# A change to a kernel

A Trainium2 kernel in raw Bass. Each change is traced through the code before it is run; then its result is given, and at the end why.

## The inputs

From the reference program:

~~~python
D_MODEL = 1024
BATCH = 1
SEQ = 512
DEPTH = 2
DEC_BATCH = 8
DEC_SEQ = 1
PAST_LEN = 256
PAGE_SIZE = 128
N_EVEN = (DEPTH + 1) // 2
N_ODD = DEPTH // 2
D_MIX = D_MODEL
H_A = 4
DV_A = D_MIX // 2 // H_A
DK_A = DV_A // 2
GLA_RANK = 16
GLA_TAU = 16.0
H_B = 4
DK_B = D_MIX // 2 // H_B
DV_B = DK_B
CONV_W = 4
H_C = 8
HD_C = D_MIX // 2 // H_C
D_RNN = D_MIX // 2
H_D = 8
BD_D = D_RNN // H_D
RG_C = 8.0
D_FF = ((8 * D_MODEL // 3 + 255) // 256) * 256
CHUNK = 64
Q_BLOCK = 128
EPS = 1e-6
EVEN_SIZES = (H_A * DK_A, H_A * DK_A, H_A * DV_A, H_A * DV_A, GLA_RANK, 3 * H_B * DK_B, H_B * DV_B, H_B, H_B)
ODD_SIZES = (H_C * HD_C, H_C * HD_C, H_C * HD_C, D_RNN, D_RNN)
D_IN_EVEN = sum(EVEN_SIZES)
D_IN_ODD = sum(ODD_SIZES)
kernel_name = 'hybrid_gla_gdn_stickbreak_rglru_macaron_step'
~~~

The reference program's inputs, by name, type and shape:

~~~text
x_prompt: float32 [1, 512, 1024]
x_sample: float32 [8, 1, 1024]
state_gla: float32 [1, 8, 4, 64, 128]
state_gdn: float32 [1, 8, 4, 128, 128]
state_gdn_conv: float32 [1, 8, 3, 1536]
cache_sb_k: float32 [1, 20, 128, 8, 64]
cache_sb_v: float32 [1, 20, 128, 8, 64]
state_rg_h: float32 [1, 8, 512]
state_rg_conv: float32 [1, 8, 3, 512]
page_table: int32 [8, 2]
ln_ffn: float32 [2, 2, 1024]
ffn_w_gate: float32 [2, 2, 1024, 2816]
ffn_w_up: float32 [2, 2, 1024, 2816]
ffn_w_down: float32 [2, 2, 2816, 1024]
ln_mix_e: float32 [1, 1024]
w_in_e: float32 [1, 1024, 3608]
gla_w_gate: float32 [1, 16, 256]
gla_b_gate: float32 [1, 256]
gla_onorm: float32 [1, 128]
gdn_conv_w: float32 [1, 4, 1536]
gdn_a_log: float32 [1, 4]
gdn_dt_bias: float32 [1, 4]
gdn_onorm: float32 [1, 128]
w_out_e: float32 [1, 1024, 1024]
ln_mix_o: float32 [1, 1024]
w_in_o: float32 [1, 1024, 2560]
sb_bias: float32 [1, 8]
rg_conv_w: float32 [1, 4, 512]
rg_conv_b: float32 [1, 512]
rg_w_a: float32 [1, 8, 64, 64]
rg_b_a: float32 [1, 512]
rg_w_x: float32 [1, 8, 64, 64]
rg_b_x: float32 [1, 512]
rg_lambda: float32 [1, 512]
w_out_o: float32 [1, 1024, 1024]
ln_final: float32 [1024]
~~~

## The kernel

This version passes the check below. Parts that the changes do not touch are left out, as marked.

~~~python
from contextlib import ExitStack
import concourse.bass as bass
from concourse import mybir
F32 = mybir.dt.float32
F32R = mybir.dt.float32r
BF16 = mybir.dt.bfloat16
I32 = mybir.dt.int32
ACT = mybir.ActivationFunctionType
ALU = mybir.AluOpType
AX = mybir.AxisListType
P = 128
EPS = 1e-6
# ... lines 13 to 28 left out
def build_step(nc, i, o):
# ... lines 30 to 112 left out
    with ctx:
# ... lines 114 to 130 left out
        PS = ctx.enter_context(nc.psum_tensor("PS", [P, 8, 512], F32))
# ... lines 132 to 150 left out
        xrow = sb("xrow", [P, NB, DM], F32, st)
        xsrow = sb("xsrow", [TS, DM], F32, st)
        prow_f = sb("prow_f", [NF, P], F32, st)
        prow_a = sb("prow_a", [NA - NF, P], F32, st)
        prow_b = sb("prow_b", [NPRM - NA, P], F32, st)
        hrow_g = sb("hrow_g", [TS * (CW - 1), QKV * P], F32, st)
        hrow_r = sb("hrow_r", [TS * (CW - 1), KR * P], F32, st)
        hrow_0 = sb("hrow_0", [TS, KR * P], F32, st)
        st.close()
        st = ExitStack()
        yrow = sb("yrow", [P, NB, DM], F32, st)
        ysrow = sb("ysrow", [TS, DM], F32, st)
        st.close()
        BQ, BK, BV = 0, HB, 2 * HB
        AQ, AK, AV, AR, BZ = QKV, QKV + HP, QKV + 2 * HP, QKV + 2 * HP + HA, QKV + 2 * HP + 2 * HA
        st = ExitStack()
        oE = sb("oE", [P, E_TILES, TOK], F32R, st)
        st.close()
        st = ExitStack()
        prE = sb("prE", [P, E_TILES, TOK], F32, st)
        gla_at = ExitStack()
        eA = sb("eA", [P, HP, P], F32, gla_at)
        qgA = sb("qgA", [P, HP, P], F32, gla_at)
        kdA = sb("kdA", [P, HP, P], F32, gla_at)
        dkA = sb("dkA", [P, HP, P], F32, gla_at)
        vtA = sb("vtA", [P, HA, P], F32, gla_at)
        attT = sb("attT", [P, 2, HP, P], F32, gla_at)
        gla_at.close()
        stA_s = sb("stA_s", [P, TS, HP, DV], F32, st)
        kdtA = sb("kdtA", [P, HP, P], F32, st)
        egA = sb("egA", [P, HP, TS], F32, st)
        stB_s = sb("stB_s", [P, TS, HB, DV], F32, st)
        small = sb("small", [96, TOK], F32, st)
        wgate = sb("wgate", [RANK, HP * P], F32, st)
        gdnp = sb("gdnp", [36, 4], F32, st)
        mask_at = ExitStack()
        masks = sb("masks", [P, 6, P], F32, mask_at)
        mask_at.close()
        blocks = sb("blocks", [P, 7, C], F32, st)
        relB = sb("relB", [P, HB, P], F32, st)
        colGB = sb("colGB", [P, NB, 96], F32, st)
        stA = sb("stA", [P, HP, DV], F32, st)
        stB = sb("stB", [P, HB, DV], F32, st)
        tailE = sb("tailE", [P, QKV, TAIL], F32, st)
        kqd_at = ExitStack()
        kqd = sb("kqd", [P, HB * TS, 2 * HB * TS], F32, kqd_at)
        kqd_at.close()
        T1 = sb("T1", [P, NB, HB, C], F32, kqd_at)
        kvS = sb("kvS", [P, 4, DV], F32, kqd_at)
        kqd_at.close()
        dq = sb("dq", [P, HP, 4, P], F32, st)
        raw_at = ExitStack()
        rawE = sb("rawE", [P, 2, CW - 1 + TOK], F32, raw_at)
        raw_at.close()
        gG = sb("gG", [P, HP, TOK], F32, st)
        st.close()
        GATES_AT, L2_AT, GLA_AT = QKV, QKV + 2, AV + 2
        assert L2_AT + HB <= GLA_AT and E_TILES == GLA_AT + 2 * NB + 2
        STEPS_A, STEPS = TS, TS + HB * TS // 2
# ... lines 210 to 216 stand in the diff
            return banks(4 + j % 2, 1)
        def heads4(ap):
            return ap.rearrange("p (h t) -> p h t", h=HB)
        def qk_rel(c):
            return heads4(prE[:, AQ + c, 0:TP])
        def level_bank(p, cc, n):
            return banks(4 - 4 * p + 2 * n + cc, 1)
        def tile_pair(n):
            return 3 if n >= GLA_AT + 2 else 2 + n % 2 if n >= QKV else n % 4
        OX, OY, OQ, OK, OV = 0, KR, 2 * KR, 2 * KR + KC, 2 * KR + 2 * KC
        st = ExitStack()
        oO = sb("oO", [P, O_TILES, TOK], F32R, st)
        st.close()
        st = ExitStack()
        prO = sb("prO", [P, O_TILES, TOK], F32, st)
        tailO = sb("tailO", [P, KR, TAIL], F32, st)
        wrg = sb("wrg", [P, 2, KR, P], F32, st)
        cc = sb("cc", [P, 4, KR], F32, st)
        after = sb("after", [P, P], F32, st)
        upto = sb("upto", [P, P], F32, st)
        hide = sb("hide", [P, P], BF16, st)
        ident16 = sb("ident16", [P, P], BF16, st)
        sbb = sb("sbb", [P, 2, HC], F32, st)
        ptab = sb("ptab", [1, TS * PAGES], I32, st)
        rg_at = ExitStack()
        rawO = sb("rawO", [P, 2, CW - 1 + TOK], F32, rg_at)
        rgR = sb("rgR", [P, KR, TOK], F32, rg_at)
        rgI = sb("rgI", [P, KR, TOK], F32, rg_at)
        rgA = sb("rgA", [P, KR, TOK], F32, rg_at)
        rgT = sb("rgT", [P, KR, TOK], F32, rg_at)
        rg_at.close()
        vtok = sb("vtok", [P, NB, WC], F32, st)
        ktok = sb("ktok", [P, NB, WC], F32, st)
        rowS = sb("rowS", [TS, 3, WC], F32, st)
        rowX = sb("rowX", [TAIL, 2, KR * P], F32, st)
        pages = sb("pages", [P, 4, PAGES, WC], F32, st)
        late_pages = [prO[:, OV:OV + 2, 0:WC], prO[:, OV + 2:OV + 4, 0:WC], ktok[:, 0:2, :], ktok[:, 2:4, :]]
        q_rows = nc.dram_tensor("q_rows", (TS, WC), F32, kind="Internal").ap()
        qrow, kq = tmp[:, 0:2, 0:WC], tmp[:, 2:2 + PAGES, 0:WC]
        smS = sb("smS", [P, 3, PAGES, TS, HC], F32, st)
        smW = sb("smW", [P, PAGES, TS, TS, HC], F32, st)
        smO = sb("smO", [P, WC], F32, st)
        own = sb("own", [P, HC], F32, st)
        of_sample = sb("of_sample", [P, PAGES, TS], F32, st)
        st.close()
        shared.close()
        st = ExitStack()
        VALUE_BANKS, KEY_BANKS = (3, 4, 5, 7), (6, 3, 4, 5)
        skL = sb("skL", [P, SCORES], F32, st)
        skX = sb("skX", [P, 2, SCORES], F32, st)
        skZ = sb("skZ", [P, 3, SCORES], F32, st)
        skR = sb("skR", [P, 3 * P], F32, st)
        st.close()
        st = ExitStack()
        sample_at = st
        cutB = sb("cutB", [P, NB, 5, HB, C], F32, st)
        X = sb("X", [P, NB, 2, HB, C], F32, st)
        colS = sb("colS", [P, NB, 4, HB], F32, st)
        colE = sb("colE", [P, NB, HB], F32, st)
# ... lines 276 to 337 left out
        (sa_bc, sa_eg, sa_zero, sa_diag, sa_ks, sa_ksc, sa_kst, sa_qk, sa_vn, sa_r, sa_rc, sa_b, sa_kv, sa_st, sa_o) = (
            sem("sa_" + n) for n in "bc eg zero diag ks ksc kst qk vn r rc b kv st o".split())
# ... lines 340 to 612 left out
        def _(act):
# ... lines 614 to 795 left out
            def gdn_first(p):
                act.wait_ge(gb_d0, 2 * (p + 1))
                for cc in range(2):
                    act.activation(X[:, 2 * p + cc, 0].rearrange("p h s -> p (h s)"), level_bank(p, cc, 1)[:, 0:HB * C],
                                   ACT.Copy).then_inc(gb_d0c, 1)
            def level(p, l):
                act.wait_ge(gb_t1, 2 * (NTH[p, l] + 1))
                r = slice(C if l == 6 else 0, P)
                for cc in range(2):
                    act.activation(T1[r, 2 * p + cc].rearrange("p h s -> p (h s)"), level_bank(p, cc, 0)[r, 0:HB * C],
                                   ACT.Copy).then_inc(gb_t1c, 1)
            def key_copies(c):
                u = 4 if c < 2 else 0
                act.wait_ge(gb_kb, 2 * c + 1)
                act.wait_ge(gb_c1, c + 1)
                act.wait_ge(gb_qg, NB)
                for h in range(HB):
                    last = act.activation(kd(c)[:, h, :], banks(u, 1)[:, h * P:(h + 1) * P], ACT.Copy,
                                          scale=colS[:, c, 3, h:h + 1])
                last.then_inc(gb_kd, 1)
            def solved(c):
                u, t = 4 if c < 2 else 0, slice(c * P, (c + 1) * P)
                act.wait_ge(gb_w, 2 * c + 1)
                act.activation(prE[:, BK:BK + HB, t], heads4(banks(u + 2, 1)), ACT.Copy).then_inc(gb_wc, 1)
                act.wait_ge(gb_w, 2 * c + 2)
                act.activation(prE[:, BV:BV + HB, t], heads4(banks(u + 3, 1)), ACT.Copy).then_inc(gb_uc, 1)
            def gdn_output(c):
                t = slice(c * P, (c + 1) * P)
                act.wait_ge(gb_o, c + 1)
                act.activation(prE[:, BV:BV + HB, t], heads4(banks(6 + c % 2, 1)), ACT.Copy).then_inc(gb_oc, 1)
                squares(NORM_E + c, sqC, banks(6 + c % 2, 1))
            def gates_silu(n):
                act.wait_ge(pe_read, E_TILES + 1)
                act.activation(prE[:, n:n + 4, :], prE[:, n:n + 4, :], ACT.Silu)
            def states(*steps):
                for j in steps:
                    update_products(j)
            def squares(n, dst, src):
                act.activation(dst, src, ACT.Square).then_inc(hn_sq, 1)
            def root(n, dst, psum):
                act.wait_ge(hn_sum, n + 1)
                act.wait_ge(hn_done, n)
                link(act.activation(dst, psum, ACT.Ln, scale=1.0 / DV, bias=EPS))
                act.activation(dst, dst, ACT.Exp, scale=-0.5).then_inc(hn_rn, 1)
            def gla_squares(g):
                if g == 0:
                    act.wait_ge(sa_o, 2)
                    act.wait_ge(gb_qg, NB)
                squares(2 * HB + g, sqG, prE[:, AV + g, :])
            def gla_root(g):
                root(2 * HB + g, two(rnG), pair(0))
            def gla_high(g):
                act.wait_ge(hn_done, 2 * HB + g + 1)
                act.activation(oE[:, AR + g, :], prE[:, AV + g, :], ACT.Copy).then_inc(o_hi, 1)
            def samples_squares():
                squares(NORM_E - 1, qkS[:], prE[:, BV:BV + HB, TP:TOK])
            def samples_root():
                root(NORM_E - 1, beS[:], banks(0, 1)[:, 0:HB * TS].rearrange("p (h b) -> p h b", h=HB))
            def samples_high():
                act.wait_ge(hn_done, NORM_E)
                act.activation(oE[:, BZ:BZ + HB, TP:TOK], prE[:, BV:BV + HB, TP:TOK], ACT.Copy).then_inc(o_hi, 1)
            def chunk_root(c):
                root(NORM_E + c, rnC, banks(6 + c % 2, 1))
            def chunk_high(c):
                t = slice(c * P, (c + 1) * P)
                act.wait_ge(hn_done, NORM_E + c + 1)
                act.activation(oE[:, BZ:BZ + HB, t], prE[:, BV:BV + HB, t], ACT.Copy).then_inc(o_hi, 1)
            def gdn():
                samples_start()
                gdn_inputs(0)
                gates_silu(AR)
                gates_silu(BZ)
                act.preload_act_table_set(LN_EXP)
                samples_keys()
                gdn_inputs(1)
# ... lines 871 to 886 stand in the diff
                        samples_squares()
                    elif l == 4:
# ... lines 889 to 895 stand in the diff
                key_copies(1)
                solved(1)
                gdn_output(0)
                key_copies(2)
                solved(2)
                chunk_root(0)
                gdn_output(1)
                key_copies(3)
                solved(3)
                chunk_root(1)
                chunk_high(0)
                gdn_output(2)
                chunk_root(2)
                chunk_high(1)
                gdn_output(3)
                chunk_root(3)
                chunk_high(2)
                chunk_high(3)
            def samples_start():
                act.wait_ge(sa_bc, 1)
                act.activation(egS[:], banks(6, 1)[:, 0:HB * TS].rearrange("p (h b) -> p h b", h=HB), ACT.Exp)\
                   .then_inc(sa_eg, 1)
            def samples_keys():
                act.wait_ge(sa_ks, 1)
                act.activation(kqR[:], banks(6, 1)[0:2 * HB * TS, P:P + DV], ACT.Copy).then_inc(sa_ksc, 1)
            def samples_e():
                act.wait_ge(sa_ks, 2)
                act.activation(qaR[:], banks(7, 1)[0:HA * TS, P:P + DV], ACT.Copy).then_inc(sa_ksc, 1)
                act.wait_ge(sa_r, 1)
                act.activation(vaR[:].rearrange("p a b -> p (a b)"), banks(6, 1)[0:TS, :], ACT.Copy).then_inc(sa_rc, 1)
                act.wait_ge(sa_r, 2)
                act.activation(vnR[:], banks(7, 1)[0:HB * TS, 2 * P:2 * P + DV], ACT.Copy).then_inc(sa_rc, 1)
            def update_products(j):
                act.wait_ge(sa_b, j + 1)
                for e in range(2):
                    n = 2 * j + e
                    if n >= 4:
                        act.wait_ge(sa_st, n - 3)
                    k = AK + e if j < STEPS_A else BK + (n - 2 * STEPS_A) // TS
                    b = TP + (j if j < STEPS_A else (n - 2 * STEPS_A) % TS)
                    act.activation(kvS[:, n % 4, :], state_bank(j)[:, e * P:(e + 1) * P], ACT.Copy,
                                   scale=prE[:, k, b:b + 1]).then_inc(sa_kv, 1)
            def project_o():
                b = FIRST["mix_o0"]
                for n in range(O_TILES):
                    split_ahead(b, 4, 0, n)
                    if 1 <= n <= KR:
                        act.wait_ge(conv_step_o, 8 * n)
                        act.activation(prO[:, OX + n - 1, :], tmp[:, (n - 1) % 2, :], ACT.Identity,
                                       bias=col("rg_conv_b", n - 1)).then_inc(xo_ready, 1)
                    if n == KR + 1:
                        softplus_abs(cc[:, 2, :], prm[:, PRM["rg_lambda"]:PRM["rg_lambda"] + KR], 0.0)\
                            .then_inc(rg_c1, 1)
                    if n >= 2 * KR and (n - 2 * KR) % 3 == 0:
                        rg_gates((n - 2 * KR) // 3)
                    if n >= 2 * KR and (n - 2 * KR) % 3 == 1:
                        rg_mult_root((n - 2 * KR) // 3)
            def rg_gates(m):
                act.wait_ge(rg_z, m + 1)
# ... lines 955 to 1083 left out
        def _(dve):
# ... lines 1085 to 1364 left out
            def level(p, l):
                dve.wait_ge(gb_dd, 2 * (NTH[p, l] + 1))
                for cc in range(2):
                    c, part = 2 * p + cc, level_bank(p, cc, 1)
                    both = X[:, c].rearrange("p d h s -> p (d h s)")
                    if l < 5:
                        dve.tensor_tensor(both, both, part, ALU.subtract).then_inc(gb_ddc, 1)
                    elif l == 5:
                        n = HB * C
                        dve.tensor_tensor(both[:, 0:n], both[:, 0:n], part[:, 0:n], ALU.subtract)
                        dve.wait_ge(gb_zero, 2 * p + cc + 1)
                        for a in range(2):
                            r = slice(a * C, (a + 1) * C)
                            last = dve.tensor_tensor(DTf(c)[r, :, r], X[r, c, 1], heads4(part[r, n:2 * n]), ALU.subtract)
                        last.then_inc(gb_ddc, 1)
                    else:
                        dve.tensor_scalar(DTf(c)[0:C, :, C:P], heads4(part[0:C, 0:HB * C]), -1.0, None, ALU.mult)\
                           .then_inc(gb_ddc, 1)
            def key_copies(c):
                u = 4 if c < 2 else 0
                dve.wait_ge(gb_kv, c + 1)
                over_c = lambda col: col.rearrange("p (h a) -> p h a", a=1).to_broadcast([P, HB, P])
                dve.tensor_tensor(kb(c), heads4(banks(u, 1)), over_c(colS[:, c, 1, :]), ALU.mult)\
                   .then_inc(gb_kb, 1)
                dve.tensor_tensor(vb(c), heads4(banks(u + 1, 1)), over_c(colGB[:, c, 64:64 + HB]), ALU.mult)\
                   .then_inc(gb_kb, 1)
            def new_values(c):
                t = slice(c * P, (c + 1) * P)
                dve.wait_ge(gb_ws, c)
                dve.wait_ge(gb_uc, c + 1)
                dve.tensor_tensor(vn, prE[:, BV:BV + HB, t], heads4(banks(4, 1)), ALU.subtract).then_inc(gb_vn, 1)
            def next_state(c):
                old, new = (stB, stB2)[c % 2], (stB2, stB)[c % 2]
                dve.wait_ge(gb_s, c + 1)
                if c == 0:
                    last = dve.tensor_copy(new[:], heads4(banks(5, 1)))
                for h in range(HB if c else 0):
                    last = dve.scalar_tensor_tensor(out=new[:, h, :], in0=old[:, h, :], scalar=colE[:, c, h:h + 1],
                                                    in1=banks(5, 1)[:, h * P:(h + 1) * P], op0=ALU.mult, op1=ALU.add)
                last.then_inc(gb_sc, 1)
            def states(*steps):
                for j in steps:
                    update_states(j)
            def norm_apply(n, y, gain, rn, gate):
                dve.wait_ge(hn_rn, n + 1)
                link(dve.scalar_tensor_tensor(out=y, in0=y, scalar=col(gain), in1=rn, op0=ALU.mult, op1=ALU.mult))
                dve.tensor_tensor(y, y, gate, ALU.mult).then_inc(hn_done, 1)
            def gla_apply(g):
                norm_apply(2 * HB + g, prE[:, AV + g, :], "gla_onorm", rnG, prE[:, AR + g, :])
            def gla_low(g):
                dve.wait_ge(o_hi, g + 1)
                dve.tensor_tensor(oE[:, AV + g, :], prE[:, AV + g, :], oE[:, AR + g, :].bitcast(F32), ALU.subtract)\
                   .then_inc(o_lo, 1)
            def samples_apply():
                s = slice(TP, TOK)
                norm_apply(NORM_E - 1, prE[:, BV:BV + HB, s], "gdn_onorm", beS[:], prE[:, BZ:BZ + HB, s])
            def chunk_apply(c):
                t = slice(c * P, (c + 1) * P)
                norm_apply(NORM_E + c, prE[:, BV:BV + HB, t], "gdn_onorm", heads4(rnC), prE[:, BZ:BZ + HB, t])
            def low(number, t):
                dve.wait_ge(o_hi, number)
                dve.tensor_tensor(oE[:, BV:BV + HB, t], prE[:, BV:BV + HB, t], oE[:, BZ:BZ + HB, t].bitcast(F32),
                                  ALU.subtract).then_inc(o_lo, 1)
            def samples_low():
                low(HA + 1, slice(TP, TOK))
            def chunk_low(c):
                low(HA + 2 + c, slice(c * P, (c + 1) * P))
            def gdn():
                samples_start()
                gdn_inputs(0)
                gdn_inputs(1, 0)
                gdn_blocks(1)
                samples_e()
# ... lines 1438 to 1458 stand in the diff
                next_state(0)
                key_copies(2)
                new_values(1)
                next_state(1)
                key_copies(3)
                chunk_apply(0)
                new_values(2)
                next_state(2)
                chunk_apply(1)
                chunk_low(0)
                new_values(3)
                next_state(3)
                chunk_apply(2)
                chunk_low(1)
                chunk_apply(3)
                chunk_low(2)
                chunk_low(3)
            def heads(ap, n=HB):
                return ap.rearrange("p (h b) -> p h b", h=n)
            def samples_start():
                s = slice(TP, TOK)
                R = HB * TS
                dve.memset(qdA, 0.0).then_inc(sa_diag, 1)
                k, q = (prE[:, t:t + HB, s] for t in (BK, BQ))
                ka, qa = (prE[:, t:t + HP, s] for t in (AK, AQ))
                dve.tensor_tensor(qkS[:], q, k, ALU.mult)
                dve.tensor_tensor(qkA[:], qa, ka, ALU.mult).then_inc(sa_diag, 1)
                dve.wait_ge(sa_bc, 1)
                dve.tensor_copy(beS[:], heads(banks(7, 1)[:, 0:R]))
                dve.wait_ge(sa_eg, 2)
                link(dve.tensor_tensor(eaS[:], egA[:], qa, ALU.mult))
                diag = qdA.rearrange("p r c -> p (r c)")
                R2, W2 = HP * TS, HA * TS
                for par in range(2):
                    r = slice(par * DKA, (par + 1) * DKA)
                    last = dve.tensor_copy(heads(diag[r, par * R2:par * R2 + (R2 - 1) * (W2 + 1) + 1:W2 + 1], HP), eaS[r])
                link(last)
                dve.wait_ge(sa_zero, 1)
                diag = kqd[:].rearrange("p r c -> p (r c)")
                step = 2 * R + 1
                dve.tensor_copy(heads(diag[:, 0:(R - 1) * step + 1:step]), k)
                dve.tensor_copy(heads(diag[:, R:R + (R - 1) * step + 1:step]), q).then_inc(sa_diag, 1)
            def samples_e():
                s = slice(TP, TOK)
                R, R2 = HB * TS, HP * TS
                v = prE[:, BV:BV + HB, s]
                dve.wait_ge(sa_kst, 1)
                turned = banks(5, 1)[:, P:2 * P]
                link(dve.tensor_tensor(vnS[:], heads(turned[:, 0:R]), egS[:], ALU.mult))
                link(dve.tensor_tensor(vnS[:], v, vnS[:], ALU.subtract))
                dve.tensor_tensor(vnS[:], vnS[:], beS[:], ALU.mult).then_inc(sa_vn, 1)
                dve.wait_ge(sa_vn, 1)
                dve.wait_ge(sa_qk, 1)
                dve.tensor_tensor(qkS[:], heads(banks(4, 1)[:, P:P + R]), vnS[:], ALU.mult)
                link(dve.tensor_tensor(v, heads(turned[:, R:2 * R]), egS[:], ALU.mult))
                dve.tensor_tensor(v, v, qkS[:], ALU.add).then_inc(sa_o, 1)
                dve.wait_ge(sa_r, 1)
                for par in range(2):
                    va = prE[:, AV + par:AV + HA:2, s]
# ... lines 1518 to 1744 left out
        def _(pe):
# ... lines 1746 to 1903 left out
                if c:
                    pe.wait_ge(ga_oc, c)
                for n in range(HA):
                    h, q = n // 2, n % 2
                    r = slice(q * DKA, (q + 1) * DKA)
                    out = banks(4 + q, 1)[:, h * P:(h + 1) * P]
                    pe.matmul(out, vtA[:, n, :], attT[:, q, h, :], start=True, stop=False)
                    mm = pe.matmul(out, stA[r, h, :], qgA[r, h, :], start=False, stop=True)
                mm.then_inc(ga_o, 1)
                pe.wait_ge(ga_kdtc, c + 1)
                for n in range(HA):
                    h, q = n // 2, n % 2
                    mm = mm1(banks(3, 1)[q * DKA:(q + 1) * DKA, HP * P + h * DV:HP * P + (h + 1) * DV],
                             kdtA[:, h, q * DKA:(q + 1) * DKA], vtA[:, n, :])
                mm.then_inc(ga_s, 1)
            def row_of(r, width=P):
                def of(rows):
                    return ident[0:rows, r:r + 1].to_broadcast([rows, width])
                return of
            def gdn_inputs(c):
                t = slice(c * P, (c + 1) * P)
                bank = lambda n, h: banks(n, 1)[:, h * P:(h + 1) * P]
                if c:
                    pe.wait_ge(gb_eg, c)
                for h in range(HB):
                    mm = mm1(bank(0, h), row_of(32 + h)(96), small[:, t])
                mm.then_inc(gb_in, 1)
                if c:
                    pe.wait_ge(gb_out, 3 * c - 2)
                for h in range(HB):
                    mm = mm1(bank(3, h), prE[:, BK + h, t], prE[:, BQ + h, t])
                mm.then_inc(gb_in, 1)
                if c:
                    pe.wait_ge(gb_out, 3 * c - 1)
                for h in range(HB):
                    mm = mm1(bank(2, h), prE[:, BK + h, t], prE[:, BK + h, t])
                mm.then_inc(gb_in, 1)
                if c:
                    pe.wait_ge(gb_out, 3 * c)
                for h in range(HB):
                    mm = mm1(bank(1, h), row_of(64 + h)(96), small[:, t])
                mm.then_inc(gb_in, 1)
            TURNS = (((0, 0), (1, 1)), ((1, 0), (0, 1)))
            def gdn_first(p):
                pe.wait_ge(gb_dt0, 2 * (p + 1))
                if p == 0:
                    pe.wait_ge(sa_rc, 2)
                    pe.wait_ge(sa_o, 2)
                else:
                    pe.wait_ge(gb_out, 3 * NB)
                    pe.wait_ge(gb_eg, NB)
                for tiles in TURNS:
                    mm = []
                    for h in range(HB):
                        for a, cc in tiles:
                            r = slice(a * C, (a + 1) * C)
                            mm.append(mm1(level_bank(p, cc, 1)[r, h * C:(h + 1) * C], X[r, 2 * p + cc, 1, h, :], ident[r, r]))
                mm[-1].then_inc(gb_d0, 1)
                mm[-2].then_inc(gb_d0, 1)
# ... lines 1963 to 1969 stand in the diff
                if l > 1:
                    pe.wait_ge(gb_ddc, 2 * (NTH[p, l - 1] + 1))
                if l == 6:
                    for cc in range(2):
                        c = 2 * p + cc
                        for h in range(HB):
                            mm = mm1(level_bank(p, cc, 0)[C:P, h * C:(h + 1) * C], L21(c)[:, h, :], X[0:C, c, 0, h, :])
                    mm.then_inc(gb_t1, 2)
                    return
                for tiles in TURNS:
                    mm = []
                    for h in range(HB):
                        for a, cc in tiles:
                            r, c = slice(a * C, (a + 1) * C), 2 * p + cc
                            mm.append(mm1(level_bank(p, cc, 0)[r, h * C:(h + 1) * C], cutB[r, c, l - 1, h, :], X[r, c, 0, h, :]))
                mm[-1].then_inc(gb_t1, 1)
                mm[-2].then_inc(gb_t1, 1)
            def gla_sum(g):
                pe.wait_ge(hn_sq, 2 * HB + g + 1)
                for half in range(2):
                    mm = mm1(pair(0)[:, half, :], ones[:], sqG[:, half * HALF:(half + 1) * HALF])
                mm.then_inc(hn_sum, 1)
            def samples_sum():
                pe.wait_ge(hn_sq, NORM_E)
                mm1(banks(0, 1)[:, 0:HB * TS], ones[:], qkS[:].rearrange("p h b -> p (h b)")).then_inc(hn_sum, 1)
            def chunk_sum(c):
                pe.wait_ge(hn_sq, NORM_E + c + 1)
                mm1(banks(6 + c % 2, 1), ones[:], sqC).then_inc(hn_sum, 1)
            def level_merge(p, l, *steps):
                pe.wait_ge(gb_t1c, 2 * (NTH[p, l] + 1))
                for j in steps:
                    update_rows(j)
                if p == 1 and l < 4:
                    gla_sum(l)
                elif p == 1 and l == 4:
                    samples_sum()
                if l == 6:
                    for cc in range(2):
                        c = 2 * p + cc
                        for h in range(HB):
                            mm = mm1(level_bank(p, cc, 1)[0:C, h * C:(h + 1) * C], T1[C:P, c, h, :], DTf(c)[C:P, h, C:P])
                    mm.then_inc(gb_dd, 2)
                    return
                for tiles in TURNS:
                    mm = []
                    for d in range(2):
                        for h in range(HB):
                            for a, cc in tiles:
                                r, c = slice(a * C, (a + 1) * C), 2 * p + cc
                                out = level_bank(p, cc, 1)[r, (HB * d + h) * C:(HB * d + h + 1) * C]
                                w, x = X[r, c, 1, h, :], T1[r, c, h, :]
                                mm.append(mm1(out, *((x, w) if d else (w, x))))
                mm[-1].then_inc(gb_dd, 1)
                mm[-2].then_inc(gb_dd, 1)
            def key_turns(c):
                u, t = 4 if c < 2 else 0, slice(c * P, (c + 1) * P)
                if c == 0:
                    pe.wait_ge(gb_ddc, 2 * (NTH[0, 6] + 1))
                    pe.wait_ge(sa_kv, 2 * STEPS)
                elif c == 2:
                    pe.wait_ge(gb_t1c, 2 * len(LEVELS))
                    pe.wait_ge(sa_kv, 2 * STEPS)
# ... lines 2032 to 2034 left out
                for h in range(HB):
                    turn(banks(u, 1)[:, h * P:(h + 1) * P], prE[:, BK + h, t], P)
                    mm = turn(banks(u + 1, 1)[:, h * P:(h + 1) * P], prE[:, BV + h, t], P)
                mm.then_inc(gb_kv, 1)
            def solve(c):
                u = 4 if c < 2 else 0
                pe.wait_ge(gb_kb, 2 * c + 2)
                pe.wait_ge(gb_ddc, 2 * (NTH[c // 2, 6] + 1))
                if c % 2:
                    pe.wait_ge(gb_wc, c)
                    pe.wait_ge(gb_uc, c)
                for h in range(HB):
                    mm = mm1(banks(u + 2, 1)[:, h * P:(h + 1) * P], kb(c)[:, h, :], DTf(c)[:, h, :])
                mm.then_inc(gb_w, 1)
                for h in range(HB):
                    mm = mm1(banks(u + 3, 1)[:, h * P:(h + 1) * P], DTf(c)[:, h, :], vb(c)[:, h, :])
                mm.then_inc(gb_w, 1)
            def past_values(c):
                t = slice(c * P, (c + 1) * P)
                state = (stB, stB2)[c % 2]
                pe.wait_ge(gb_sc, c)
                pe.wait_ge(gb_wc, c + 1)
                pe.wait_ge(gb_kd, 2)
                for h in range(HB):
                    mm = mm1(banks(4, 1)[:, h * P:(h + 1) * P], prE[:, BK + h, t], state[:, h, :])
                mm.then_inc(gb_ws, 1)
            def new_of(c, h):
                return vn[:, h, :] if c else prE[:, BV + h, 0:P]
            def state_products(c):
                if c:
                    pe.wait_ge(gb_vn, c)
                else:
                    pe.wait_ge(gb_uc, 1)
                    pe.wait_ge(gb_kb, 4)
                pe.wait_ge(gb_kd, c + 1)
                for h in range(HB):
                    mm = mm1(banks(5, 1)[:, h * P:(h + 1) * P], kd(c)[:, h, :], new_of(c, h))
                mm.then_inc(gb_s, 1)
            def gdn_outputs(c):
                t = slice(c * P, (c + 1) * P)
                state = (stB, stB2)[c % 2]
                if c < 2:
                    pe.wait_ge(gb_wc, 2)
                    pe.wait_ge(gb_uc, 2)
                else:
                    pe.wait_ge(hn_rn, NORM_E + c - 1)
                pe.wait_ge(gb_qg, NB)
                pe.wait_ge(gb_mask, c + 1)
                for h in range(HB):
                    out = banks(6 + c % 2, 1)[:, h * P:(h + 1) * P]
                    if c:
                        pe.matmul(out, state[:, h, :], prE[:, BQ + h, t], start=True, stop=False)
                    mm = pe.matmul(out, new_of(c, h), qk_rel(c)[:, h, :], start=c == 0, stop=True)
                mm.then_inc(gb_o, 1)
            def gdn():
                samples_start()
                gdn_inputs(0)
                samples_keys()
                gdn_inputs(1)
                samples_e()
# ... lines 2095 to 2110 stand in the diff
                key_turns(1)
                solve(1)
                state_products(0)
                gdn_outputs(0)
                key_turns(2)
                past_values(1)
                solve(2)
                chunk_sum(0)
                state_products(1)
                gdn_outputs(1)
                key_turns(3)
                past_values(2)
                solve(3)
                chunk_sum(1)
                state_products(2)
                gdn_outputs(2)
                past_values(3)
                chunk_sum(2)
                state_products(3)
                gdn_outputs(3)
                chunk_sum(3)
                pe.wait_ge(gb_sc, NB)
            def samples_start():
                pe.wait_ge(ga_oc, NB)
                pe.wait_ge(ga_sc, NB)
                pe.wait_ge(hn_done, 2 * HB)
                R = HB * TS
                for h in range(HB):
                    mm1(banks(6, 1)[:, h * TS:(h + 1) * TS], row_of(32 + h)(96), small[:, TP:TOK])
                    mm = mm1(banks(7, 1)[:, h * TS:(h + 1) * TS], row_of(64 + h)(96), small[:, TP:TOK])
                mm.then_inc(sa_bc, 1)
                pe.wait_ge(sa_diag, 2)
                mm1(banks(4, 1)[:, P:P + R], ones[:], qkS[:].rearrange("p h b -> p (h b)"))
                for q in range(2):
                    r = slice(q * DKA, (q + 1) * DKA)
                    mm = mm1(banks(4 + q, 1)[:, 0:HP * TS], ones[r, :], qkA[r].rearrange("p h b -> p (h b)"))
                mm.then_inc(sa_qk, 1)
            def samples_keys():
                R = HB * TS
                pe.wait_ge(sa_diag, 3)
                pe.wait_ge(sa_eg, 2)
                for r in range(R):
                    mm = pe.matmul(banks(6, 1)[0:2 * R, P:P + DV], kqd[:, r, :], stB_s[:, r % TS, r // TS, :],
                                   start=r == 0, stop=r == R - 1)
                mm.then_inc(sa_ks, 1)
            def samples_e():
                R = HB * TS
                pe.wait_ge(e_loaded, 96)
                for r in range(HP * TS):
                    mm = pe.matmul(banks(7, 1)[0:HA * TS, P:P + DV], qdA[:, r, :], stA_s[:, r % TS, r // TS, :],
                                   start=r == 0, stop=r == HP * TS - 1)
                mm.then_inc(sa_ks, 1)
                pe.wait_ge(sa_ksc, 2)
                turn(banks(5, 1)[:, P:P + 2 * R], kqR[:], 2 * R)
                turn(banks(5, 1)[:, P + 2 * R:P + 2 * R + HA * TS], qaR[:], HA * TS).then_inc(sa_kst, 1)
                for h in range(HA):
                    mm = turn(banks(6, 1)[0:TS, h * P:(h + 1) * P], prE[:, AV + h, TP:TOK], P)
                mm.then_inc(sa_r, 1)
                pe.wait_ge(sa_vn, 1)
                turn(banks(7, 1)[0:R, 2 * P:2 * P + DV], vnS[:].rearrange("p h b -> p (h b)"), P).then_inc(sa_r, 1)
            def update_rows(j):
                if j >= 2:
                    pe.wait_ge(sa_kv, 2 * (j - 1))
                out = state_bank(j)
                if j < STEPS_A:
                    for q in range(2):
                        mm = mm1(out[q * DKA:(q + 1) * DKA, 0:HP * P], ident[0:TS, j:j + 1].to_broadcast([TS, DKA]),
                                 vaR[:].rearrange("p (h q) v -> p q h v", q=2)[:, q])
                else:
                    for e in range(2):
                        mm = mm1(out[:, e * P:(e + 1) * P], row_of(2 * (j - STEPS_A) + e)(HB * TS), vnR[:])
                mm.then_inc(sa_b, 1)
# ... lines 2183 to 2418 left out
~~~

## The check

Each version is built for the chip and then run in the instruction-level simulator with its race detector on. The run must end, and the outputs must be finite and agree with the reference within bounds. A version can fail by a data race, a semaphore race, a deadlock, NaN or inf, wrong values, a read of memory that it has not written, or a refusal by the build. The simulator fills memory that was never written with NaN and refuses most reads of bytes that still belong to an earlier tile.

## Change 1, to the kernel above

~~~diff
--- before.py
+++ after.py
@@ -210,7 +210,7 @@
         assert HP == 2 and HB == 4
         LEVELS = [(p, l) for l in range(1, 7) for p in range(2)]
         NTH = {at: n for n, at in enumerate(LEVELS)}
-        STATES_BY = {(p, l): 4 * (l - 1) if p == 0 else 0 for p, l in LEVELS}
+        STATES_BY = {(p, l): 4 * l - 2 if p == 0 else 0 for p, l in LEVELS}
         NORMS_BY = {(1, l): 2 * HB + l for l in range(1, 6)}
         NORM_E = 2 * HB + HA + 1
         def state_bank(j):
@@ -871,16 +871,24 @@
                 samples_e()
                 gdn_inputs(2)
                 gdn_inputs(3)
+                gdn_first(0)
+                states(0, 1)
+                level(0, 1)
                 gla_squares(0)
-                gdn_first(0)
+                states(2, 3)
+                gla_root(0)
                 gdn_first(1)
-                gla_root(0)
-                for l in range(1, 7):
+                gla_squares(1)
+                level(1, 1)
+                states(4, 5)
+                gla_root(1)
+                gla_high(0)
+                for l in range(2, 7):
                     level(0, l)
                     if l < 4:
                         gla_squares(l)
                     level(1, l)
-                    states(*range(4 * l - 4, 4 * l))
+                    states(*range(4 * l - 2, min(4 * l + 2, STEPS)))
                     if l < 4:
                         gla_root(l)
                     if l == 3:
@@ -889,7 +897,7 @@
                         samples_root()
                     elif l == 5:
                         samples_high()
-                    if 1 <= l <= 4:
+                    if l <= 4:
                         gla_high(l - 1)
                 key_copies(0)
                 solved(0)
@@ -1438,21 +1446,25 @@
                 gdn_inputs(2)
                 gdn_inputs(3, 2)
                 gdn_blocks(3)
-                for l in range(1, 7):
-                    states(4 * l - 4, 4 * l - 3)
-                    if l == 6:
-                        states(22, 23)
-                    level(0, l)
-                    if l == 6:
-                        key_copies(0)
-                    else:
-                        states(4 * l - 2, 4 * l - 1)
+                states(0, 1)
+                level(0, 1)
+                states(2, 3)
+                gla_apply(0)
+                states(4, 5)
+                level(1, 1)
+                for l in range(2, 7):
                     if l < 5:
                         gla_apply(l - 1)
                     elif l == 5:
                         samples_apply()
-                    if 2 <= l <= 5:
+                    if l < 6:
                         gla_low(l - 2)
+                    states(4 * l - 2, 4 * l - 1)
+                    level(0, l)
+                    if l < 6:
+                        states(4 * l, 4 * l + 1)
+                    else:
+                        key_copies(0)
                     level(1, l)
                 samples_low()
                 key_copies(1)
@@ -1963,7 +1975,7 @@
             def level_products(p, l):
                 if l == 1:
                     pe.wait_ge(gb_d0c, 2 * (p + 1))
-                else:
+                if p == 0:
                     pe.wait_ge(sa_kv, 2 * STATES_BY[p, l])
                 if (p, l) in NORMS_BY:
                     pe.wait_ge(hn_rn, NORMS_BY[p, l])
@@ -2095,16 +2107,22 @@
                 gdn_inputs(2)
                 gdn_inputs(3)
                 gdn_first(0)
+                update_rows(0)
+                update_rows(1)
+                level_products(0, 1)
+                level_merge(0, 1, 2, 3)
+                gla_sum(0)
                 gdn_first(1)
-                gla_sum(0)
-                for l in range(1, 6):
+                level_products(1, 1)
+                level_merge(1, 1, 4, 5)
+                for l in range(2, 6):
                     level_products(0, l)
                     level_products(1, l)
-                    level_merge(0, l, 4 * l - 4, 4 * l - 3)
-                    level_merge(1, l, 4 * l - 2, 4 * l - 1)
+                    level_merge(0, l, 4 * l - 2, 4 * l - 1)
+                    level_merge(1, l, 4 * l, 4 * l + 1)
                 level_products(0, 6)
                 level_products(1, 6)
-                level_merge(0, 6, 20, 21, 22, 23)
+                level_merge(0, 6, 22, 23)
                 key_turns(0)
                 level_merge(1, 6)
                 solve(0)
~~~

### Trace

1. Hunks in order.
 - Hunk 1: `STATES_BY[0, l]` goes from 4(l-1) to 4l-2. It is used only in the `sa_kv` wait.
 - Hunk 2 (ACT): `gla_squares(0)` moves after `level(0, 1)`. `gdn_first(1)` and `gla_root(0)` move after `states(2, 3)`. Level 1 is peeled, and states become 0..5, then four per level.
 - Hunk 3 (ACT): the guard becomes `l <= 4` for `gla_high(l - 1)`.
 - Hunk 4 (DVE): level 1 is peeled, and `states`, `gla_apply` and `gla_low` move.
 - Hunk 5 (PE): the `sa_kv` wait covers p == 0 at all levels and is dropped for p == 1.
 - Hunk 6 (PE): rows 0 and 1 go before `level_products(0, 1)`. `gla_sum(0)` still follows pair 0's work but now precedes `gdn_first(1)`. Banks 0 to 7 and `sa_b`, `sa_kv`, `gb_t1c`, `hn_*` are involved.

2. Banks. `level_bank(p, cc, n)` = 4-4p+2n+cc. Pair 0 uses banks 4,5 (n=0) and 6,7 (n=1); pair 1 uses 0,1 and 2,3. `state_bank(j)` is bank 4 + j%2. TS=8, HB=4, so STEPS_A=8, STEPS=24, NORM_E=13.

3. Are rows 0 and 1 safe in banks 4 and 5 before level 1? Earlier readers are the DVE reads in `samples_e`. `gdn_first(0)` waits `sa_o` 2 and `sa_rc` 2 ahead of them on PE, and `sa_rc` also covers `vaR` and `vnR`. `gdn_inputs` uses only banks 0 to 3. Closed by `pe.wait_ge(sa_o, 2)`.

4. Does `level_products(0, l)` wait for every row issued?
 - l=1: rows 0,1, wait 2*2=4.
 - l=2: rows 0..5, wait 12.
 - l=4: rows 0..13, wait 28.
 - l=6: rows 0..21, wait 44. Rows 22,23 follow in `level_merge(0, 6, 22, 23)`, and `key_turns(0)` waits 48.
 Each step gives two `sa_kv` increments, so all counts match. Dropping the p == 1 wait removes only a wait for 0.

5. Do rows overwrite T1 sources? `level_merge(0, l, ...)` waits `gb_t1c` 2*(NTH+1) first: 2 at (0,1), 6 at (0,2), 22 at (0,6). Row j waits `sa_kv` 2(j-1), so row j-2 in the same bank has been copied. Closed.

6. Does writing `kvS` earlier hit `kqd`, whose bytes it shares? ACT has passed `sa_ks` 1 in `samples_keys`, which the last PE read of `kqd` increments. Closed.

7. Deadlock trial, first trips.
 - ACT `states(0, 1)` gets `sa_b` 2 and no `sa_st` wait applies (n<4), giving `sa_kv` 4.
 - PE products (0,1), ACT `level(0, 1)` giving `gb_t1c` 2, PE rows 2,3 with waits 2 and 4.
 - ACT `gla_squares(0)` gives `hn_sq` 9; `states(2, 3)` waits `sa_st` up to 4, which DVE `states(0, 1)` is to provide.
 - PE `gla_sum(0)`, ACT `gla_root(0)` giving `hn_rn` 9, PE `gdn_first(1)`, then products (1,1) with `gb_d0c` 4 and `hn_rn` 9.
 - PE rows 4,5 wait `sa_kv` 6 and 8. ACT `states(4, 5)` waits `sa_st` 5..8 from DVE `states(2, 3)`, before DVE `level(1, 1)`.
 - `gla_root(1)` waits `hn_sum` 10 and `hn_done` 9; DVE `gla_apply(0)` precedes its `level(1, 1)`. No cycle.

8. Middle and last trips. At l=2 DVE `gla_apply(1)` needs `hn_rn` 10, given before ACT leaves level 1; `gla_low(0)` needs `o_hi` 1 from `gla_high(0)`. ACT `states(6..9)` waits `sa_st` up to 16, DVE steps through 7. At l=5 `samples_apply` needs `hn_rn` 13 from ACT l=4, and `gla_low(3)` needs `o_hi` 4, also l=4. `samples_high` follows. At l=6 ACT runs `range(22, 24)`; DVE `states(22, 23)` waits on copies that need the merge's rows and, ahead of them on ACT, `level(1, 6)`, whose products PE issues before the merge. No cycle. The hidden `update_states` is called in unchanged step order.

9. Norm buffers. `sqG` is rewritten by `gla_squares(1)` after `gla_root(0)` saw `hn_sum` 9. `rnG` is rewritten by `gla_root(1)` after `hn_done` 9. If `rnG` shares bytes with DVE scratch from `gdn_blocks(3)`, ACT has by then waited `sa_st` in `states(2, 3)`, after those DVE instructions. Closed.

10. Who has released banks 0 and 1 when `gla_sum(0)` writes `pair(0)`? `NORMS_BY` guards `level_bank(1, cc, 0)`, and `samples_sum` uses bank 0, so `pair(0)` is taken as banks 0 and 1. Previously `gdn_first(1)` ran first with `pe.wait_ge(gb_out, 3 * NB)` and `pe.wait_ge(gb_eg, NB)`. PE `gdn_inputs(3)` writes bank 1 last, and for an earlier chunk its reuse waits `gb_out` 3c; thus `gb_out` 12 is the release of bank 1 for chunk 3. `gdn_inputs(3)` itself waits only `gb_out` 9.

11. Does another PE wait imply `gb_out` 12 now?
 - `gb_dt0` 2 concerns chunks 0 and 1.
 - `gb_d0c` 2 and `gb_t1c` 2 are ACT copies of pair 0.
 - `sa_kv` 4 covers steps 0 and 1, whose ACT copies skip the `sa_st` wait.
 - `hn_sq` 9 comes from `gla_squares(0)`, after `gb_qg` NB.
 The ACT wait on `sa_st` comes after `gla_squares(0)`, so it is too late.

12. Does `gb_qg` NB imply it? Its incrementing lines are left out, as are the `gb_out` ones. PE `gdn_outputs(0)` waits `gb_qg` although it has already waited on late DVE increments (`gb_ddc` 22). ACT `key_copies` waits it after `gb_kb`, also DVE. Those waits would be redundant were `gb_qg` incremented by DVE, so it probably belongs to GpSimd scaling q. GpSimd cannot touch PSUM, so it is not itself the reader of bank 1. The separate `gb_out` and `gb_eg` waits likewise suggest DVE for `gb_out`. On that reading nothing orders the last bank 1 read before `gla_sum(0)`.

13. Consequence. Half 1 of `gla_sum(0)` writes bank 1 on all partitions. The Trainium skill's PSUM page says engines must be kept apart by bank and quadrant, and nothing arbitrates a collision. Bank 0 is likely covered through `gb_eg`, but bank 1 is exposed. If the hidden ACT inputs wait on that DVE read, this closes.

14. Weighing: counts, buffers and progress hold. The remaining fault is `gla_sum(0)` hoisted over the waits `gb_out` 12 and `gb_eg` 4 in `gdn_first(1)`. It rests on an inferred owner of `gb_qg`, so it is likely rather than certain. The forecast is a race on bank 1, with a pass possible if a hidden wait covers it.

Verdict before the run: it fails with a data race (chance of passing: 40 in 100).

### Result

The version passed the check.

## Why change 1 passed

A near version failed with a data race:

~~~text
PsumBankConflict: PSUM bank conflict (core 0): PE WRITE(PS) and the earlier Activation READ(PS) both use PSUM bank 4, partitions 0-31, and nothing orders them: the earlier instruction is Activation instruction #313 and engine PE is only synchronized with Activation instructions through #311.
Prior Instruction I-2297 : ACT Activation out=[dt.float32@kvS_set+128:[[512, 128], [1, 128]]] in=[dt.float32@PS_set+2176:[[4096, 128], [1, 128]], 0, dt.float32@prE_set+8312:[[14560, 128], [1, 1]], 0] func=ActivationFunctionType.Copy  update:S[sa_kv]++1
[cut]
~~~

From that version to this one:

~~~diff
--- before.py
+++ after.py
@@ -1976,5 +1976,5 @@
                 if l == 1:
                     pe.wait_ge(gb_d0c, 2 * (p + 1))
-                else:
+                if p == 0:
                     pe.wait_ge(sa_kv, 2 * STATES_BY[p, l])
                 if (p, l) in NORMS_BY:
~~~

The easiest break is level 1 of pair 0. PE now issues `update_rows(0)` and `update_rows(1)` into banks 4 and 5, then `level_products(0, 1)` writes `level_bank(0, cc, 0)`, the same banks. ACT must first finish the four `update_products` reads. `if p == 0: pe.wait_ge(sa_kv, 2 * STATES_BY[p, l])` waits for 2 * 2 = 4, one increment per copy.

The near version had `else:`, so at l == 1 PE waited only on `gb_d0c` 2, incremented by the earlier `gdn_first(0)` copies. Its message fits: offset 2176 = 4 * 512 + 128 is bank 4, second 128 columns, and `kvS_set+128` is slot 1, which fits e = 1 of any even j. The scale operand settles j: with TOK = 520, `prE_set+8312` is 15 * 520 + 512, tile AK + 1 at column TP, so #313 is the copy for j = 0, e = 1. PE was synchronized only through #311. The writer is likely a matmul of `level_products(0, 1)`; the message does not name it.

Before the change, `STATES_BY[0, 1]` was 0 and no row preceded level 1, so the `else:` was harmless there. For pair 1 the count is 0, so dropping its wait loses nothing.

The deciding rule comes from the message and from the Trainium skill's PSUM page: two engines on one bank and quadrant must be ordered, even at different addresses. A chip run is not run.

The trace in hindsight. Step 4 reached the deciding wait and counted it correctly: "l=1: rows 0,1, wait 2*2=4". The forecast then followed steps 10 to 14, which feared `gla_sum(0)` in bank 1 ahead of `pe.wait_ge(gb_out, 3 * NB)`. The passing version contains that reordering and the checker found no conflict, so some ordering covers the accesses it saw; which wait supplies it is not shown, and `gb_qg` or the ACT input sequence is only likely.

Step 12's conclusion, that nothing orders the last bank 1 read before `gla_sum(0)`, was false. It rested on inferring that `gb_qg` belongs to GpSimd because its waits would otherwise be redundant. The owner is not printed, and even a GpSimd owner could itself have waited on the bank 1 read. Printed code shows that the method is unsound: `key_turns(2)` repeats `pe.wait_ge(sa_kv, 2 * STEPS)`, which `key_turns(0)` on the same queue has already met. A redundant wait identifies no producer. Printed code also shows `pe.wait_ge(hn_sq, 2 * HB + g + 1)` following ACT's `act.wait_ge(gb_qg, NB)`, a path step 12 dismissed on that guess. The other recounted numbers hold.

To carry over. When row writes are moved ahead of products that share their PSUM banks, check that the product's wait counts every copy of those rows at the first level too. Do not infer a semaphore's producer from whether a wait on it looks redundant.
